# A change to a kernel

A Trainium2 kernel in raw Bass. Each change is traced through the code before it is run; then its result is given, and at the end why.

## The inputs

From the reference program:

~~~python
D_MODEL = 1024
BATCH = 1
SEQ = 1024
DEPTH = 2
DEC_BATCH = 8
DEC_SEQ = 1
PAST_LEN = 8192
PAGE_SIZE = 128
N_MIXERS = 2
N_DN_LAYERS = (DEPTH + 1) // 2
N_S5_LAYERS = DEPTH // 2
DN_QK_HEADS = 8
DN_V_HEADS = 16
DN_HEAD_K = 128
DN_HEAD_V = 128
DN_KEY_DIM = DN_QK_HEADS * DN_HEAD_K
DN_VAL_DIM = DN_V_HEADS * DN_HEAD_V
DN_CONV_DIM = 2 * DN_KEY_DIM + DN_VAL_DIM
DN_CONV_W = 4
DN_CHUNK = 64
DN_IN_DIM = DN_CONV_DIM + DN_VAL_DIM + 2 * DN_V_HEADS
S5_GROUP = 16
S5_GROUPS = D_MODEL // S5_GROUP
S5_STATE = 64
FFN_HIDDEN = -(-(8 * D_MODEL) // (3 * 256)) * 256
EPS = 1e-6
kernel_name = 'hybrid_gdn_s5_decoder_step'
~~~

The reference program's inputs, by name, type and shape:

~~~text
x_prompt: float32 [1, 1024, 1024]
x_sample: float32 [8, 1, 1024]
state_dn_ssm: float32 [1, 8, 16, 128, 128]
state_dn_conv: float32 [1, 8, 3, 4096]
state_s5_re: float32 [1, 8, 64, 64]
state_s5_im: float32 [1, 8, 64, 64]
norm_mix_g: float32 [2, 1024]
norm_ffn_g: float32 [2, 1024]
final_norm_g: float32 [1024]
w_dn_in: float32 [1, 1024, 6176]
dn_conv_w: float32 [1, 4, 4096]
dn_a_log: float32 [1, 16]
dn_dt_bias: float32 [1, 16]
dn_norm_g: float32 [1, 128]
w_dn_out: float32 [1, 2048, 1024]
s5_a_re: float32 [1, 64, 64]
s5_a_im: float32 [1, 64, 64]
s5_log_dt: float32 [1, 64]
s5_b_re: float32 [1, 64, 64, 16]
s5_b_im: float32 [1, 64, 64, 16]
s5_c_re: float32 [1, 64, 16, 64]
s5_c_im: float32 [1, 64, 16, 64]
s5_d: float32 [1, 1024]
w_s5_glu: float32 [1, 1024, 2048]
w_ffn_in: float32 [2, 1024, 5632]
w_ffn_out: float32 [2, 2816, 1024]
~~~

## The kernel

This version passes the check below. Parts that the changes do not touch are left out, as marked.

~~~python
import math
from contextlib import ExitStack
import numpy as np
import concourse.bass as bass
from concourse import mybir
F32 = mybir.dt.float32
F32R = mybir.dt.float32r
ALU = mybir.AluOpType
AF = mybir.ActivationFunctionType
P = 128
D = 1024
KT = D // P
T = 1024
B = 8
N = T + B
NC3 = 3
NB = N // NC3
# ... lines 18 to 20 left out
FT = FF // P
UW = KT * P
# ... lines 23 to 29 left out
NPAIR = 32
PQ = 4
SR = NPAIR // PQ
XC = NBLK + 1 + B
UC = XC + B
NF = FT // 2
UNITS_MIX, UNITS_FFN, UNITS_GLU = 8, 6, 2
N_UNITS = 1 + HQK * UNITS_MIX + 2 * (FT // 2) * UNITS_FFN + KT * UNITS_GLU
def build(nc, dr, plan):
    ctx = ExitStack()
    with ctx:
        def sb(name, shape, dt=F32, c=ctx):
            return c.enter_context(nc.sbuf_tensor(name, shape, dt))
        def sem(name):
            return ctx.enter_context(nc.semaphore(name))
        x = sb("x", [P, KT, N])
        hhi = sb("hhi", [P, KT, N], F32R)
        hlo = sb("hlo", [P, KT, N], F32R)
        wtick = sb("wtick", [P, 2])
        wraw = sb("wraw", [P, 2, UW])
        whi = sb("whi", [P, 2, UW], F32R)
        wlo = sb("wlo", [P, 2, UW], F32R)
        ones = sb("ones", [P, P])
        ident = sb("ident", [P, P])
        gains = sb("gains", [P, 5, KT])
        ps = ctx.enter_context(nc.psum_tensor("ps", [P, 8, 512], F32))
        w_loaded = [sem("w_loaded0"), sem("w_loaded1")]
        w_hi = sem("w_hi")
# ... lines 58 to 64 stand in the diff
        out_conv = sem("out_conv")
        out_sp = sem("out_sp")
        out_state = sem("out_state")
        u_store = [sem(f"u_store{k}") for k in range(KT)]
        inner_in = [sem("inner_in0"), sem("inner_in1")]
        outer_in = [sem("outer_in0"), sem("outer_in1")]
        bc_in = sem("bc_in")
        ee_kept = sem("ee_kept")
        cp_kept = sem("cp_kept")
        wt_kept = sem("wt_kept")
        kk_kept = sem("kk_kept")
        y_store = sem("y_store")
        y_in = sem("y_in")
        s5_out = [sem("s5_out0"), sem("s5_out1")]
        out_y = sem("out_y")
        sems = {"PE": sem("pe_steps"), "ACT": sem("act_steps"), "DVE": sem("dve_steps"), "POOL": sem("pool_steps")}
        class Eng:
            def __init__(self, who, eng):
                self.who, self.e = who, eng
                self.n, self.seen, self.pfx, self.i = 0, {}, "", 0
            def begin(self, phase, i):
                self.i, self.pfx = i, f"{phase}{i}."
            def go(self, ins, *names):
                ins.then_inc(sems[self.who], 1)
                self.n += 1
                for name in names:
                    if name is not None:
                        plan[(self.who, self.pfx + name)] = self.n
                return ins
            def until(self, who, value):
                if value > self.seen.get(who, 0):
                    self.e.wait_ge(sems[who], value)
                    self.seen[who] = value
            def after(self, who, name):
                value = plan.get((who, self.pfx + name))
                if value is None:
                    plan["missing"].add((who, self.pfx + name))
                    value = 1
                self.until(who, value)
            def do(self, ins, *names):
                self.go(ins, *names)
                if self.who != "PE":
                    self.until(self.who, self.n)
# ... lines 108 to 110 left out
            def mark(self):
                self.do(nc.scalar.activation(eps_t[:, 1:2], eps_t[:, 0:1], AF.Copy), "marked")
            def end(self):
                plan[(self.who, self.pfx + "end")] = self.n
            def bank(self, name):
                b = plan.get(("bank", self.pfx + name))
                if b is None:
                    plan["missing"].add(("bank", self.pfx + name))
                    b = 0
                return b
            def meet(self):
                for who in sems:
                    value = plan.get((who, self.pfx + "end"), 0)
                    if value:
                        self.until(who, value)
        unit_base = {}
        ub = 0
        for ph, per, cnt in (("prolog", 1, 1), ("mix", UNITS_MIX, HQK), ("ffn0", UNITS_FFN, FT // 2),
                             ("glu", UNITS_GLU, KT), ("ffn1", UNITS_FFN, FT // 2)):
            unit_base[ph] = (ub, per)
            ub += per * cnt
        assert ub == N_UNITS
        def ffn_units(ph):
            b0 = unit_base[ph][0]
            out = []
            for f in range(NF + 1):
                if f < NF:
# ... lines 138 to 141 left out
        m0 = unit_base["mix"][0]
# ... lines 143 to 147 left out
        stream += [m0 + UNITS_MIX * (HQK - 1) + u for u in (6, 7)] + ffn_units("ffn0")
        stream += list(range(unit_base["glu"][0], unit_base["ffn1"][0])) + ffn_units("ffn1")
        place = {u: k for k, u in enumerate(stream)}
        glu0 = place[unit_base["glu"][0]]
        assert sorted(stream) == list(range(N_UNITS))
        def blk(n):
            return slice(n * NB, (n + 1) * NB)
        def unit(ph, i, u):
            base, per = unit_base[ph]
            return base + i * per + u
# ... lines 158 to 166 stand in the diff
                    w_h = whi[:, s, kt * P:(kt + 1) * P]
                    w_l = wlo[:, s, kt * P:(kt + 1) * P]
                    for w, r in ((w_h, hhi), (w_h, hlo), (w_l, hhi)):
                        ins = nc.tensor.matmul(out, w, r[:, kt, blk(n)], start=k == 0, stop=k == 3 * KT - 1)
# ... lines 171 to 176 stand in the diff
                m = 4 * half + mm
                for n in range(NC3):
                    out = ps[:, bank(m, n), 0:NB]
                    k = 0
                    for kt in range(2):
                        c = kt * 512 + mm * P
                        for w, r in ((whi, rhi), (whi, rlo), (wlo, rhi)):
                            ins = nc.tensor.matmul(out, w[:, s, c:c + P], r[:, kt, blk(n)], start=k == 0, stop=k == 5)
                            k += 1
                    p.go(ins, f"out{m}.{n}")
            plan[("PE", f"unit{u}")] = p.n
        def add_out(v):
            for m in range(KT):
                for n in range(NC3):
                    v.after("PE", f"out{m}.{n}")
                    v.do(nc.vector.tensor_tensor(x[:, m, blk(n)], ps[:, 3 * (m % 2) + n, 0:NB], x[:, m, blk(n)], ALU.add), f"x{m}.{n}")
        def norm_pe(p, banks=0):
            for kt in range(KT):
                p.after("ACT", f"sq{kt}")
                for n in range(NC3):
                    ins = nc.tensor.matmul(ps[:, banks + n, 0:NB], ones[:, :], nsq[:, kt % 2, blk(n)], start=kt == 0, stop=kt == KT - 1)
                p.do(ins, f"ss{kt}")
        LOGEXP = "natural_log_exp_and_others"
        def norm_act(a):
            nc.scalar.preload_act_table_set(LOGEXP)
            for kt in range(KT):
                if kt >= 2:
                    a.after("PE", f"ss{kt - 2}")
                a.do(nc.scalar.activation(nsq[:, kt % 2, :], x[:, kt, :], AF.Square), f"sq{kt}")
            a.after("PE", f"ss{KT - 1}")
# ... lines 207 to 225 stand in the diff
        sc = sb("sc", [P, 5, NPAIR])
        dskip = sb("dskip", [32, KT, PQ])
        R = lambda k: sc[:, kept[k]] if k in kept else tsc[:, k]
        mixc = ctx.enter_context(ExitStack())
        mix = {}
        def m_(name, shape):
            mix[name] = sb(name, shape, F32, mixc)
            return mix[name]
# ... lines 234 to 260 left out
        nsq = qkv[:, 0:2]
        nr = zb[:, 1]
        nh = qkv[:, 2:4]
        ba = zb[:, 0]
# ... lines 265 to 273 stand in the diff
                ins = nc.tensor.transpose(ps[:, 0, c * 32:(c + 1) * 32], ba[0:32, c * P:(c + 1) * P], ident[0:32, 0:32])
            ins = nc.tensor.transpose(ps[0:B, 1, 0:32], ba[0:32, T:N], ident[0:32, 0:32])
            p.do(ins, "bat")
            p.after("DVE", "g")
            nc.tensor.matmul(ps[:, 2, 0:128], upin[:, :], tabs[:, 1].rearrange("p c h -> p (c h)"), start=True, stop=True)
            nc.tensor.matmul(ps[:, 2, 128:256], slow[:, :], tabs[:, 1].rearrange("p c h -> p (c h)"), start=True, stop=True)
# ... lines 280 to 289 stand in the diff
            a.after("DVE", "z")
            a.e.wait_ge(in_par, 16 * 6)
            a.do(nc.scalar.activation(bst[:, 1, :], bst[:, 0, :], AF.Exp, scale=-1.0), "eb")
            a.do(nc.scalar.activation(bst[:, 3, :], bst[:, 3, :], AF.Exp, scale=-1.0), "ez")
            a.do(nc.scalar.activation(bst[:, 5, 0:HV], alog[:, 0, :], AF.Exp), "ea")
            a.do(nc.scalar.activation(R(0), par[:, 2], AF.Exp), "dt")
            a.do(nc.scalar.activation(bst[:, 3, :], bst[:, 3, :], AF.Ln, bias=1.0), "ln")
            a.after("PE", "cum")
            a.do(nc.scalar.activation(tabs[:, 2:5].rearrange("p t c h -> p (t c h)"), ps[:, 2, 0:384], AF.Exp), "tab")
            a.do(nc.scalar.activation(stab[:, 0].rearrange("p h b -> p (h b)"), ps[:, 3, 0:128], AF.Exp), "stab")
            a.after("DVE", "rth")
# ... lines 301 to 307 stand in the diff
            v.e.wait_ge(in_par, 16 * 6)
            for t in range(2):
                src = ps[:, 0, 0:256].rearrange("p (c f) -> p c f", f=32)[:, :, 16 * t:16 * t + 16]
                v.do(V.tensor_copy(bst[:, 2 * t, 0:nb_].rearrange("p (c h) -> p c h", h=HV), src))
# ... lines 312 to 321 left out
            v.after("ACT", "ln")
# ... lines 323 to 360 left out
        def mix_pe(p):
# ... lines 362 to 364 left out
            def use(b, who, name):
                if b in held:
                    p.after(*held[b])
                held[b] = (who, name)
                plan[("bank", p.pfx + name)] = b
                return b
            def take(who, name):
                nonlocal dense
                dense += 1
                return use(DENSE[(dense - 1) % 7], who, name)
# ... lines 375 to 378 left out
            def dense_steps(i, t):
                u = unit("mix", i, t)
                s = wait_weights(p, u)
                for n in range(NC3):
                    b = take("ACT", f"{i}.cv{t}.{n}" if t < 4 else f"{i}.z{t - 4}.{n}")
                    k = 0
                    for kt in range(KT):
                        w_h = whi[:, s, kt * P:(kt + 1) * P]
                        w_l = wlo[:, s, kt * P:(kt + 1) * P]
# ... lines 388 to 399 left out
                p.go(nc.tensor.matmul(ps[:, b, 0:2 * w], ones[:, :], gate_buf(w), start=True, stop=True), g + "ones")
# ... lines 401 to 468 left out
            def slot(i, q, s):
# ... lines 470 to 523 left out
                piece = piece_at(q, s)
# ... lines 525 to 590 left out
        def mix_act(a):
# ... lines 592 to 607 left out
            def root(i, j):
                g = f"{i}."
                for n in range(NC3):
                    a.after("PE", g + f"nk{j}.{n}")
                    a.go(A.activation(sqr[j][:, blk(n)], ps[:, a.bank(g + f"ln{j}.{n}"), 0:NB], AF.Ln, bias=eps_t[:, 0:1]), g + f"ln{j}.{n}")
                a.after("ACT", g + f"ln{j}.{NC3 - 1}")
                a.go(A.activation(sqr[j], sqr[j], AF.Exp, scale=-0.5), g + f"nr{j}")
# ... lines 615 to 644 left out
            def slot(i, q, s):
# ... lines 646 to 650 left out
                if s == 4 and q % 2:
                    k = 2 * i + q // 2 + 1
                    if k < 2 * HQK:
                        a.e.wait_ge(out_state, 16 * k)
                        A.dma_start(S0[:, :, :], dr["sin"][k // 2, :, B * (k % 2):B * (k % 2 + 1)]).then_inc(in_state, 16)
# ... lines 656 to 671 left out
                if h is not None and s == 11:
                    a.after("DVE", f"{i}.snew{h}.1")
                    A.dma_start(dr["sout"][i, :, B * h:B * (h + 1)], S0[:, :, :]).then_inc(out_state, 16)
            def state_out(i):
                a.after("DVE", f"{i}.{NQ - 1}.S{QCH - 1}")
                A.dma_start(dr["sp"][i], S[:, :, :]).then_inc(out_sp, 16)
            A.dma_start(cst[:, :, :, :], dr["cin"][0]).then_inc(in_conv, 16)
            A.dma_start(S0[:, :, :], dr["sin"][0, :, 0:B]).then_inc(in_state, 16)
            for i in range(HQK):
# ... lines 681 to 704 left out
                A.dma_start(dr["cso"][i], cso[:, :, :, :]).then_inc(out_conv, 16)
                A.dma_start(dr["cpo"][i], cpo[:, :, :]).then_inc(out_conv, 16)
                if i + 1 < HQK:
                    A.dma_start(cst[:, :, :, :], dr["cin"][i + 1]).then_inc(in_conv, 16)
# ... lines 709 to 743 left out
        def mix_dve(v):
# ... lines 745 to 859 left out
            def slot(i, q, s):
# ... lines 861 to 863 left out
                piece = piece_at(q, s - 1)
# ... lines 865 to 996 left out
        def rotation(p):
            held = [None] * 8
            turn = 0
            def take(who, name):
                nonlocal turn
                b = turn % 8
                if held[b] is not None:
                    p.after(*held[b])
                held[b] = (who, name)
                plan[("bank", p.pfx + name)] = b
                turn += 1
                return b
            return take
# ... lines 1010 to 1018 stand in the diff
                            project(p, unit(ph, f, 2 * j + 1), lambda n: take("DVE", f"ab{f}.{j}.{n}"), f"u{f}.{j}.")
# ... lines 1020 to 1042 stand in the diff
                    if f < NF:
                        if f >= 2:
                            a.after("PE", f"out{f - 2}.{KT - 1}.{NC3 - 1}")
                        for j in range(2):
                            for n in range(NC3):
                                a.after("PE", f"g{f}.{j}.{n}")
                                if f >= 1:
                                    a.after("DVE", f"ab{f - 1}.{j}.{n}")
                                a.go(nc.scalar.activation(sg[:, j, blk(n)], ps[:, a.bank(f"sg{f}.{j}.{n}"), 0:NB], AF.Silu), f"sg{f}.{j}.{n}")
                            if ph == "ffn0" and j == 0 and 0 <= f - 3 < SR:
                                table_act_drain(a, f - 3)
                            if ph == "ffn0" and j == 1 and f == 0:
                                a.after("DVE", "red")
                                a.go(nc.scalar.activation(tsc[:, 8:10].rearrange("p a b -> p (a b)"), tsc[:, 3:5].rearrange("p a b -> p (a b)"), AF.Sin), "trig")
                            for n in range(NC3):
                                a.after("DVE", f"ab{f}.{j}.{n}")
                                a.go(nc.scalar.activation(ahi[:, f % 2, j, blk(n)], ab[:, j, blk(n)], AF.Copy), f"ahi{f}.{j}.{n}")
# ... lines 1060 to 1069 stand in the diff
                for f in range(NF + 1):
                    if f < NF:
                        side = table_dve(v, f) if ph == "ffn0" else iter(())
                        share = 1400 if f == 0 else 7600 if f == 1 else 4300
                        def aside():
                            left = share
                            while left > 0:
                                left -= next(side, share)
                        for j in range(2):
                            for n in range(NC3):
                                v.after("PE", f"u{f}.{j}.{n}")
                                v.after("ACT", f"sg{f}.{j}.{n}")
                                v.go(V.tensor_tensor(ab[:, j, blk(n)], ps[:, v.bank(f"ab{f}.{j}.{n}"), 0:NB], sg[:, j, blk(n)], ALU.mult), f"ab{f}.{j}.{n}")
                                if n >= 1:
                                    low(f, j, n - 1)
                                if n < NC3 - 1:
                                    aside()
                            low(f, j, NC3 - 1)
                            if j == 0:
                                aside()
                        for _ in side:
# ... lines 1091 to 1100 stand in the diff
        ab = sb("ab", [P, 2, N])
        n_sq, n_r, n_h = sg, sb("n_r", [P, N]), ab
        rf = {"sg": sg, "ab": ab}
        lam = sb("lam", [P, 2, 9, NPAIR])
# ... lines 1105 to 1122 left out
        ahi = f_("ahi", [P, 2, 2, N], F32R)
        alo = f_("alo", [P, 2, 2, N], F32R)
# ... lines 1125 to 1152 left out
        keep_tab = nc.dram_tensor("keep_tab", (SR, P, TABW), F32, kind="Internal").ap()
        keep_ee = nc.dram_tensor("keep_ee", (SR, P, 2, PQ, NBLK), F32, kind="Internal").ap()
        keep_u = nc.dram_tensor("keep_u", (SR, P, STEP, UC), F32, kind="Internal").ap()
        keep_y = nc.dram_tensor("keep_y", (SR, P, STEP, XC), F32, kind="Internal").ap()
# ... lines 1157 to 1301 left out
        def table_act_start(a, f):
# ... lines 1303 to 1310 left out
            if 0 <= r < SR:
                if r:
                    a.after("DVE", f"bp{r - 1}")
                A.dma_start(bq[:, :, :, :], dr["b"][r]).then_inc(bc_in, 16)
                A.dma_start(cq[:, :, :, :], dr["c"][r]).then_inc(bc_in, 16)
# ... lines 1316 to 1330 left out
        def s5_sync(s):
            sp = s.e
            s.begin("s5", 0)
            def inputs(r):
# ... lines 1335 to 1339 left out
                sp.dma_start(tab[o][:, 0:TWT], keep_tab[r, :, 0:TWT]).then_inc(inner_in[o], 16)
                sp.wait_ge(u_store[r], 16)
                sp.dma_start(uu[r % 3][:, :, :], keep_u[r].rearrange("(g c) j n -> (c j) g n", c=G16)).then_inc(inner_in[o], 16)
            def tables(r):
# ... lines 1344 to 1348 left out
                sp.dma_start(tab[o][:, TWT:TABW], keep_tab[r, :, TWT:TABW]).then_inc(outer_in[o], 16)
                sp.dma_start(eel[o][:, :, :, :], keep_ee[r]).then_inc(outer_in[o], 16)
                sp.dma_start(xp[o][:, :, :, NBLK + 1:XC], dr["s5i"][r]).then_inc(outer_in[o], 16)
            def store_u(kt):
                s.after("DVE", f"hs{kt}")
                sp.dma_start(keep_u[kt], hs[:, kt % 3]).then_inc(u_store[kt], 16)
            for who in ("PE", "ACT", "DVE"):
                s.until(who, plan.get((who, "ffn00.end"), 1))
            sp.wait_ge(ee_kept, 16 * SR)
            sp.wait_ge(cp_kept, 16 * SR)
            sp.wait_ge(wt_kept, 16 * SR)
            sp.wait_ge(kk_kept, 32 * STEP * SR)
# ... lines 1361 to 1366 left out
            for kt in range(KT):
                sp.wait_ge(u_store[kt], 16)
            inputs(1)
            tables(1)
            for r in range(SR):
# ... lines 1372 to 1374 left out
                for j in range(STEP):
                    sp.dma_start(keep_y[r].rearrange("(g c) j n -> j c g n", c=G16)[j], yg[G16 * j:G16 * (j + 1), :, :]).then_inc(y_store, 16)
# ... lines 1377 to 1379 left out
                sp.dma_start(dr["s5o"][r], sto[r % 2][:, :, :, :]).then_inc(s5_out[r % 2], 16)
# ... lines 1381 to 1383 left out
                sp.wait_ge(y_store, 16 * STEP * (r + 1))
                sp.dma_start(yl, keep_y[r].rearrange("p j n -> p (j n)")).then_inc(y_in, 16)
        def s5_pool(g):
# ... lines 1387 to 1390 left out
            g.e.wait_ge(ee_kept, 16 * SR)
            g.e.wait_ge(cp_kept, 16 * SR)
            g.e.wait_ge(wt_kept, 16 * SR)
            g.e.wait_ge(kk_kept, 32 * STEP * SR)
# ... lines 1395 to 1397 left out
            for r in range(SR):
# ... lines 1399 to 1403 left out
                if r >= 2:
                    g.e.wait_ge(s5_out[o], 16 * (r // 2))
# ... lines 1406 to 1423 left out
        def s5_dve(v):
# ... lines 1425 to 1471 left out
        def s5_pe(p):
# ... lines 1473 to 1507 left out
        def s5_act(a):
            A = nc.scalar
            norm_act(a)
            def inner(r):
# ... lines 1512 to 1515 left out
                for c in range(2):
                    a.after("PE", f"vv{r}.{c}")
                    for p0, p1 in ((0, 3), (3, PQ)):
                        a.go(A.activation(vv[:, c, p0:p1], ps[:, 2 * c + p0 // 3, 0:(p1 - p0) * UC].rearrange("p (a b) -> p a b", b=UC), AF.Copy), f"vv{r}")
# ... lines 1520 to 1531 left out
            def high(r):
                a.e.wait_ge(y_in, 16 * (r + 1))
                yt = yl3[:, :, 0:NBLK].rearrange("p j c -> p c j")
                a.go(A.activation(hhi[:, r, 0:T].rearrange("p (c j) -> p c j", j=STEP), yt, AF.Copy))
                a.do(A.activation(hhi[:, r, T:N], yl3[:, 0, NBLK + 1:XC], AF.Copy), f"hi{r}")
            inner(0)
            for r in range(SR):
                if r + 1 < SR:
# ... lines 1540 to 1543 left out
            high(SR - 1)
        def glu_pe(p):
            free = [None] * 8
            k = 0
            def take(drain):
                nonlocal k
                b = k % 8
                if free[b] is not None:
                    p.after(*free[b])
                free[b] = drain
                k += 1
                return b
            for m in range(KT):
                project(p, unit("glu", m, 0), lambda n: take(("DVE", f"ab{m}.{n}")), f"a{m}.")
                project(p, unit("glu", m, 1), lambda n: take(("ACT", f"sig{m}.{n}")), f"b{m}.")
        def glu_act(a):
            k = 3
            for m in range(KT):
                for n in range(NC3):
# ... lines 1563 to 1565 left out
                    a.go(nc.scalar.activation(rf["sg"][:, 0, blk(n)], ps[:, k % 8, 0:NB], AF.Sigmoid), f"sig{m}.{n}")
                    k += 1
                k += 3
        def glu_dve(v):
            V = nc.vector
            k = 0
            for m in range(KT):
                for n in range(NC3):
                    v.after("ACT", f"sig{m}.{n}")
                    if m >= 1:
                        v.after("DVE", f"x{m - 1}.{n}")
                    v.go(V.tensor_tensor(rf["ab"][:, 0, blk(n)], ps[:, k % 8, 0:NB], rf["sg"][:, 0, blk(n)], ALU.mult), f"ab{m}.{n}")
                    k += 1
                k += 3
# ... lines 1580 to 1591 stand in the diff
        def program(who, eng, table):
            nonlocal nsq, nr, nh
            E = Eng(who, eng)
            for ph, cnt in PH:
                if ph == "prolog":
                    nsq, nr, nh = base_nrm
                else:
                    nsq, nr, nh = n_sq, n_r, n_h
                for i in range(cnt):
                    E.begin(ph, i)
                    table[ph](E)
                    E.end()
                    E.meet()
        @block.sync
        def _(sp):
# ... lines 1607 to 1613 stand in the diff
                        sp.wait_ge(w_split, k - 1)
                    sp.dma_start(wraw[:, k % 2, :], dr["w"][stream[k]]).then_inc(w_loaded[k % 2], 16)
            weights(0, glu0 + 4)
            s5_sync(Eng("SP", sp))
            weights(glu0 + 4, N_UNITS)
        @block.gpsimd
        def _(pool):
            G = nc.gpsimd
            G.memset(ones[:, :], 1.0)
            G.memset(wtick[:, :], 0.0)
            G.memset(eps_t[:, 0:1], EPS).then_inc(const_ready, 1)
# ... lines 1625 to 1629 left out
            select(ident[:, :], ones[:, :], [[-1, P]], 0, 1, ALU.is_equal)
            select(upin[:, :], ones[:, :], [[1, P]], 0, -1)
            select(incl[:, :], incl[:, :], [[1, P]], 0, -1, fill=-30000.0)
            select(slow[:, :], ones[:, :], [[-1, P]], -1, 1).then_inc(const_ready, 1)
# ... lines 1634 to 1651 left out
            G.memset(eps_t[:, 2:3], 0.0).then_inc(const_ready, 1)
            def split(k0, k1):
                for k in range(k0, k1):
                    slot = k % 2
                    pool.wait_ge(w_loaded[slot], 16 * (k // 2 + 1))
                    if k >= 2:
                        pool.wait_ge(sems["PE"], plan.get(("PE", f"unit{stream[k - 2]}"), 1))
                    G.tensor_tensor(wtick[:, 1:2], wtick[:, 0:1], wtick[:, 0:1], ALU.add)
                    G.tensor_copy(whi[:, slot, :], wraw[:, slot, :]).then_inc(w_hi, 1)
                    pool.wait_ge(w_hi, k + 1)
                    G.tensor_tensor(wlo[:, slot, :], wraw[:, slot, :], whi[:, slot, :].bitcast(F32), ALU.subtract).then_inc(w_split, 1)
# ... lines 1663 to 1688 stand in the diff
        @block.tensor
        def _(pe):
            program("PE", pe, pe_t)
def _shapes():
    return {
        "x": (P, KT, N), "w": (N_UNITS, P, UW), "gains": (P, 5, KT), "alog": (P, 2, HV), "cw": (P, HQK, 4, CONVW),
        "ng": (P, 1), "cin": (HQK, P, 4, 3, B), "sin": (HQK, P, 2 * B, P), "par": (P, 3, NPAIR),
        "b": (SR, P, 2, PQ, G16), "c": (SR, P, 2, PQ, G16), "s5i": (SR, P, 2, PQ, B), "d": (P, KT),
    }, {
        "y": (P, KT, N), "sp": (HQK, P, 2, P), "sout": (HQK, P, 2 * B, P), "cpo": (HQK, P, 4, 3),
        "cso": (HQK, P, 4, 3, B), "s5o": (SR, P, 2, PQ, 1 + B),
    }
def program(nc, plan):
    ins, outs = _shapes()
    dr = {k: nc.dram_tensor("in_" + k, s, F32, kind="ExternalInput").ap() for k, s in ins.items()}
    dr |= {k: nc.dram_tensor("out_" + k, s, F32, kind="ExternalOutput").ap() for k, s in outs.items()}
    dr |= {k: nc.dram_tensor("scr_" + k, (D, N), F32, kind="Internal").ap() for k in ("us", "ys")}
    build(nc, dr, plan)
def kernel(**inp):
    import concourse.bacc as _bacc
    from concourse.bass_utils import run_bass_kernel_spmd as _run
    I = {k: np.asarray(v) for k, v in inp.items()}
    A = {}
# ... lines 1712 to 1715 left out
    def out_unit(w, k, half):
        return w[k * P:(k + 2) * P, half * 512:(half + 1) * 512].reshape(2, P, 512).transpose(1, 0, 2).reshape(P, UW)
    wi, wo = I["w_dn_in"][0], I["w_dn_out"][0]
    kd, vd = HQK * P, HV * P
    ba = np.zeros((D, P), np.float32)
    ba[:, 0:2 * HV] = wi[:, 2 * kd + 2 * vd:]
    units = [proj_unit(ba, 0)]
    for g in range(HQK):
        for c in (kd + g * P, g * P, 2 * kd + 2 * g * P, 2 * kd + (2 * g + 1) * P, 2 * kd + vd + 2 * g * P, 2 * kd + vd + (2 * g + 1) * P):
            units.append(proj_unit(wi, c))
        units += [out_unit(wo, 2 * g, 0), out_unit(wo, 2 * g, 1)]
    def ffn(l):
        w1, w2 = I["w_ffn_in"][l], I["w_ffn_out"][l]
        for f in range(0, FT, 2):
            for j in range(2):
                units.append(proj_unit(w1, (f + j) * P))
                units.append(proj_unit(w1, FF + (f + j) * P))
            units.extend([out_unit(w2, f, 0), out_unit(w2, f, 1)])
    ffn(0)
    for m in range(KT):
        units.append(proj_unit(I["w_s5_glu"][0], m * P))
        units.append(proj_unit(I["w_s5_glu"][0], D + m * P))
    ffn(1)
    A["w"] = np.stack(units)
    nm, nf = I["norm_mix_g"], I["norm_ffn_g"]
    A["gains"] = np.stack([nm[0], nf[0], nm[1], nf[1], I["final_norm_g"]]).reshape(5, KT, P).transpose(2, 0, 1)
# ... lines 1742 to 1752 left out
    def rounds(re, im):
        t = np.stack([gp(re), gp(im)], 1)
        return t.reshape(P, 2, SR, PQ, t.shape[-1]).transpose(2, 0, 1, 3, 4)
# ... lines 1756 to 1761 left out
    plan = {}
    for _ in range(2):
# ... lines 1764 to 1787 left out
~~~

## The check

Each version is built for the chip and then run in the instruction-level simulator with its race detector on. The run must end, and the outputs must be finite and agree with the reference within bounds. A version can fail by a data race, a semaphore race, a deadlock, NaN or inf, wrong values, a read of memory that it has not written, or a refusal by the build. The simulator fills memory that was never written with NaN and refuses most reads of bytes that still belong to an earlier tile.

## Change 1, to the kernel above

~~~diff
--- before.py
+++ after.py
@@ -58,7 +58,7 @@
         w_split = sem("w_split")
         lev_done = sem("lev_done")
         const_ready = sem("const_ready")
-        in_x = sem("in_x")
+        in_x = [sem(f"in_x{n}") for n in range(NC3)]
         in_par = sem("in_par")
         in_conv = sem("in_conv")
         in_state = sem("in_state")
@@ -158,9 +158,11 @@
         def wait_weights(p, u):
             p.e.wait_ge(w_split, place[u] + 1)
             return place[u] % 2
-        def project(p, u, bank, name):
+        def project(p, u, bank, name, ready=None):
             s = wait_weights(p, u)
             for n in range(NC3):
+                if ready is not None:
+                    ready(n)
                 out = ps[:, bank(n), 0:NB]
                 k = 0
                 for kt in range(KT):
@@ -171,6 +173,21 @@
                         k += 1
                 p.go(ins, f"{name}{n}")
             plan[("PE", f"unit{u}")] = p.n
+        def project_pair(p, units, banks, names, ready):
+            at = [wait_weights(p, u) for u in units]
+            for n in range(NC3):
+                ready(n)
+                for u, s, bank, name in zip(units, at, banks, names):
+                    out = ps[:, bank(n), 0:NB]
+                    k = 0
+                    for kt in range(KT):
+                        w_h = whi[:, s, kt * P:(kt + 1) * P]
+                        w_l = wlo[:, s, kt * P:(kt + 1) * P]
+                        for w, r in ((w_h, hhi), (w_h, hlo), (w_l, hhi)):
+                            ins = nc.tensor.matmul(out, w, r[:, kt, blk(n)], start=k == 0, stop=k == 3 * KT - 1)
+                            k += 1
+                    p.go(ins, f"{name}{n}")
+                    plan[("PE", f"unit{u}")] = p.n
         def project_out(p, u, half, rhi, rlo, bank):
             s = wait_weights(p, u)
             for mm in range(4):
@@ -207,19 +224,69 @@
             for n in range(NC3):
                 a.do(nc.scalar.activation(nr[:, blk(n)], ps[:, n, 0:NB], AF.Ln, bias=eps_t[:, 0:1], scale=1.0 / D))
             a.do(nc.scalar.activation(nr[:, :], nr[:, :], AF.Exp, scale=-0.5), "rms")
-        def norm_hi(a):
+        RING = 6
+        def ring(buf, k):
+            return buf[:, :, :].rearrange("p a n -> p (a n)")[:, k % RING * NB:(k % RING + 1) * NB]
+        def square_by(n, kt, last=False):
+            if last:
+                return "DVE" if n == 2 and kt % 2 else "ACT"
+            return "DVE" if (n == 0 and kt % 2) or (n == 1 and kt < 4) else "ACT"
+        def sums(p, n, bank, last=False):
+            w = "f" if last else ""
+            b = bank("ACT", w + f"ln{n}")
             for kt in range(KT):
-                a.after("DVE", f"h{kt}")
-                a.do(nc.scalar.activation(hhi[:, kt, :], nh[:, kt % 2, :], AF.Copy), f"hi{kt}")
-        def norm_dve(v, gi):
+                p.after(square_by(n, kt, last), w + f"sq{n}.{kt}")
+                p.go(nc.tensor.matmul(ps[:, b, 0:NB], ones[:, :], ring(nsq, KT * n + kt), start=kt == 0, stop=kt == KT - 1), w + f"ss{n}.{kt}")
+        def square(e, n, kt, ready=None, last=False):
+            w = "f" if last else ""
+            k = KT * n + kt
+            if k >= RING:
+                e.after("PE", w + f"ss{(k - RING) // KT}.{(k - RING) % KT}")
+            if ready is not None:
+                ready(n, kt)
+            if e.who == "ACT":
+                e.go(nc.scalar.activation(ring(nsq, k), x[:, kt, blk(n)], AF.Square), w + f"sq{n}.{kt}")
+            else:
+                e.go(nc.vector.tensor_tensor(ring(nsq, k), x[:, kt, blk(n)], x[:, kt, blk(n)], ALU.mult), w + f"sq{n}.{kt}")
+        def root(a, n, last=False):
+            w = "f" if last else ""
+            a.after("PE", w + f"ss{n}.{KT - 1}")
+            a.do(nc.scalar.activation(nr[:, blk(n)], ps[:, a.bank(w + f"ln{n}"), 0:NB], AF.Ln, bias=eps_t[:, 0:1], scale=1.0 / D), w + f"ln{n}")
+            a.do(nc.scalar.activation(nr[:, blk(n)], nr[:, blk(n)], AF.Exp, scale=-0.5), w + f"rms{n}")
+        def norm_blocks_act(a, ready=None):
+            nc.scalar.preload_act_table_set(LOGEXP)
+            mine = [(n, kt) for n in range(NC3) for kt in range(KT) if square_by(n, kt) == "ACT"]
+            ahead = [s for s in mine if KT * s[0] + s[1] < KT + RING]
+            rest = mine[len(ahead):]
+            for n, kt in ahead:
+                square(a, n, kt, ready)
+            for n in range(NC3):
+                root(a, n)
+                for kt in range(KT):
+                    a.after("DVE", f"h{n}.{kt}")
+                    a.go(nc.scalar.activation(hhi[:, kt, blk(n)], ring(nh, KT * n + kt), AF.Copy), f"hi{n}.{kt}")
+                    if rest and (n == 0 or kt < 2):
+                        square(a, *rest.pop(0), ready)
+        def norm_blocks_dve(v, gi, ready=None):
+            V = nc.vector
+            for n in range(2):
+                for kt in range(KT):
+                    if square_by(n, kt) == "DVE":
+                        square(v, n, kt, ready)
             v.e.wait_ge(in_par, 16 * 6)
-            v.after("ACT", "rms")
-            for kt in range(KT + 1):
-                if kt < KT:
-                    v.do(nc.vector.scalar_tensor_tensor(nh[:, kt % 2, :], x[:, kt, :], gains[:, gi, kt:kt + 1], nr[:, :], ALU.mult, ALU.mult), f"h{kt}")
-                if kt >= 1:
-                    v.after("ACT", f"hi{kt - 1}")
-                    v.do(nc.vector.tensor_tensor(hlo[:, kt - 1, :], nh[:, (kt - 1) % 2, :], hhi[:, kt - 1, :].bitcast(F32), ALU.subtract), f"lo{kt - 1}")
+            for k in range(NC3 * KT + 2):
+                n, kt = divmod(k, KT)
+                if n < NC3:
+                    if k >= RING:
+                        v.after("DVE", f"lo{(k - RING) // KT}.{(k - RING) % KT}")
+                    v.after("ACT", f"rms{n}")
+                    v.go(V.scalar_tensor_tensor(ring(nh, k), x[:, kt, blk(n)], gains[:, gi, kt:kt + 1], nr[:, blk(n)], ALU.mult, ALU.mult), f"h{n}.{kt}")
+                if k >= 2:
+                    n, kt = divmod(k - 2, KT)
+                    v.after("ACT", f"hi{n}.{kt}")
+                    v.go(V.tensor_tensor(hlo[:, kt, blk(n)], ring(nh, k - 2), hhi[:, kt, blk(n)].bitcast(F32), ALU.subtract), f"lo{n}.{kt}")
+        def normed(p, n):
+            p.after("DVE", f"lo{n}.{KT - 1}")
         eps_t = sb("eps_t", [P, 4])
         par = sb("par", [P, 3, NPAIR])
         kept = {0: 0, 1: 1, 2: 2, 7: 3, 19: 4}
@@ -265,9 +332,12 @@
         bst = dwork[:, 0:8].rearrange("p a b c -> p a (b c)")
         def pro_pe(p):
             p.e.wait_ge(const_ready, 1)
-            norm_pe(p)
-            p.after("DVE", f"lo{KT - 1}")
-            project(p, unit("prolog", 0, 0), lambda n: 3 + n, "ba")
+            def low_bank(who, name):
+                plan[("bank", p.pfx + name)] = int(name[-1])
+                return int(name[-1])
+            for n in range(NC3):
+                sums(p, n, low_bank)
+            project(p, unit("prolog", 0, 0), lambda n: 3 + n, "ba", lambda n: normed(p, n))
             p.after("ACT", "ba")
             p.e.wait_ge(const_ready, 6)
             for c in range(KT):
@@ -280,10 +350,8 @@
             nc.tensor.matmul(ps[:, 2, 256:384], ones[:, :], tabs[:, 1].rearrange("p c h -> p (c h)"), start=True, stop=True)
             p.do(nc.tensor.matmul(ps[:, 3, 0:256], ones[0:B, :], bst[0:B, 7, 0:256], start=True, stop=True), "cum")
         def pro_act(a):
-            a.e.wait_ge(in_x, 16)
             a.e.wait_ge(const_ready, 1)
-            norm_act(a)
-            norm_hi(a)
+            norm_blocks_act(a, lambda n, kt: a.e.wait_ge(in_x[n], 16) if kt == 0 or (n, kt) == (1, 4) else None)
             for n in range(NC3):
                 a.after("PE", f"ba{n}")
                 a.do(nc.scalar.activation(ba[:, blk(n)], ps[:, 3 + n, 0:NB], AF.Copy), "ba")
@@ -301,7 +369,7 @@
             a.do(nc.scalar.activation(R(7), R(1), AF.Exp))
             a.do(nc.scalar.activation(R(19), R(1), AF.Exp, scale=float(STEP)), "m8")
         def pro_dve(v):
-            norm_dve(v, 0)
+            norm_blocks_dve(v, 0, lambda n, kt: v.e.wait_ge(in_x[n], 16) if (n, kt) in ((0, 1), (1, 0)) else None)
             V = nc.vector
             v.after("PE", "bat")
             nb_ = KT * HV
@@ -1010,9 +1078,17 @@
         def ffn_pe(ph):
             def body(p):
                 take = rotation(p)
+                sums(p, 0, take)
+                sums(p, 1, take)
+                def block_ready(n):
+                    if n == 1:
+                        sums(p, 2, take)
+                    normed(p, n)
                 for f in range(NF + 1):
                     if f < NF:
-                        for j in range(2):
+                        if f == 0:
+                            project_pair(p, (unit(ph, 0, 0), unit(ph, 0, 1)), (lambda n: take("ACT", f"sg0.0.{n}"), lambda n: take("DVE", f"ab0.0.{n}")), ("g0.0.", "u0.0."), block_ready)
+                        for j in range(1 if f == 0 else 0, 2):
                             project(p, unit(ph, f, 2 * j), lambda n: take("ACT", f"sg{f}.{j}.{n}"), f"g{f}.{j}.")
                             if ph == "ffn0" and j == 0 and 0 <= f - 3 < SR:
                                 table_pe(p, f - 3, take)
@@ -1020,23 +1096,36 @@
                     if f >= 1:
                         e = f - 1
                         p.after("DVE", f"alo{e}.1.{NC3 - 1}")
-                        for half in range(2):
-                            s = wait_weights(p, unit(ph, e, 4 + half))
-                            for mm in range(4):
-                                m = 4 * half + mm
+                        def piece(m, n):
+                            s = wait_weights(p, unit(ph, e, 4 + m // 4))
+                            out = ps[:, take("DVE", f"x{e}.{m}.{n}"), 0:NB]
+                            q = 0
+                            for kt in range(2):
+                                c = kt * 512 + m % 4 * P
+                                for w, r in ((whi, ahi), (whi, alo), (wlo, ahi)):
+                                    ins = nc.tensor.matmul(out, w[:, s, c:c + P], r[:, e % 2, kt, blk(n)], start=q == 0, stop=q == 5)
+                                    q += 1
+                            p.go(ins, f"out{e}.{m}.{n}")
+                            if n == NC3 - 1:
+                                plan[("PE", f"unit{unit(ph, e, 4 + m // 4)}")] = p.n
+                        if ph == "ffn1" and f == NF:
+                            for n in range(NC3):
+                                for m in range(KT):
+                                    piece(m, n)
+                                if n:
+                                    sums(p, n - 1, take, True)
+                            sums(p, NC3 - 1, take, True)
+                        else:
+                            for m in range(KT):
                                 for n in range(NC3):
-                                    out = ps[:, take("DVE", f"x{e}.{m}.{n}"), 0:NB]
-                                    q = 0
-                                    for kt in range(2):
-                                        c = kt * 512 + mm * P
-                                        for w, r in ((whi, ahi), (whi, alo), (wlo, ahi)):
-                                            ins = nc.tensor.matmul(out, w[:, s, c:c + P], r[:, e % 2, kt, blk(n)], start=q == 0, stop=q == 5)
-                                            q += 1
-                                    p.go(ins, f"out{e}.{m}.{n}")
-                            plan[("PE", f"unit{unit(ph, e, 4 + half)}")] = p.n
+                                    piece(m, n)
             return body
+        def store_y(a, n, k0, k1):
+            a.after("DVE", f"y{n}.{k1 - 1}")
+            nc.scalar.dma_start(dr["y"][:, k0:k1, blk(n)], x[:, k0:k1, blk(n)]).then_inc(out_y, 16)
         def ffn_act(ph):
             def body(a):
+                norm_blocks_act(a)
                 for f in range(NF + 1):
                     if ph == "ffn0":
                         table_act_start(a, f)
@@ -1060,10 +1149,29 @@
                         if ph == "ffn0" and 0 <= f - 2 < SR:
                             a.after("DVE", f"ee{f - 2}")
                             nc.scalar.dma_start(keep_ee[f - 2], ee[:, :, :, :]).then_inc(ee_kept, 16)
+                if ph == "ffn1":
+                    nc.scalar.preload_act_table_set(LOGEXP)
+                    added = lambda n, kt: a.after("DVE", f"x{NF - 1}.{kt}.{n}")
+                    mine = [(n, kt) for n in range(NC3) for kt in range(KT) if square_by(n, kt, True) == "ACT"]
+                    for n, kt in mine[:KT + RING]:
+                        square(a, n, kt, added, True)
+                    root(a, 0, True)
+                    for n, kt in mine[KT + RING:]:
+                        square(a, n, kt, added, True)
+                    root(a, 1, True)
+                    store_y(a, 0, 0, KT)
+                    root(a, 2, True)
+                    store_y(a, 1, 0, KT)
+                    store_y(a, 2, 0, KT // 2)
+                    store_y(a, 2, KT // 2, KT)
+                    a.e.wait_ge(out_y, 16 * 4)
+                    for k in range(2):
+                        a.e.wait_ge(s5_out[k], 16 * SR // 2)
             return body
         def ffn_dve(ph):
             def body(v):
                 V = nc.vector
+                norm_blocks_dve(v, 1 if ph == "ffn0" else 3)
                 def low(f, j, n):
                     v.after("ACT", f"ahi{f}.{j}.{n}")
                     v.go(V.tensor_tensor(alo[:, f % 2, j, blk(n)], ab[:, j, blk(n)], ahi[:, f % 2, j, blk(n)].bitcast(F32), ALU.subtract), f"alo{f}.{j}.{n}")
@@ -1091,10 +1199,19 @@
                             pass
                     if f >= 1:
                         e = f - 1
-                        for m in range(KT):
-                            for n in range(NC3):
-                                v.after("PE", f"out{e}.{m}.{n}")
-                                v.go(V.tensor_tensor(x[:, m, blk(n)], ps[:, v.bank(f"x{e}.{m}.{n}"), 0:NB], x[:, m, blk(n)], ALU.add), f"x{e}.{m}.{n}")
+                        ends = ph == "ffn1" and f == NF
+                        for m, n in ([(m, n) for n in range(NC3) for m in range(KT)] if ends else [(m, n) for m in range(KT) for n in range(NC3)]):
+                            v.after("PE", f"out{e}.{m}.{n}")
+                            v.go(V.tensor_tensor(x[:, m, blk(n)], ps[:, v.bank(f"x{e}.{m}.{n}"), 0:NB], x[:, m, blk(n)], ALU.add), f"x{e}.{m}.{n}")
+                if ph == "ffn1":
+                    added = lambda n, kt: v.after("DVE", f"x{NF - 1}.{kt}.{n}")
+                    for kt in range(1, KT, 2):
+                        square(v, NC3 - 1, kt, added, True)
+                    for n in range(NC3):
+                        v.after("ACT", f"frms{n}")
+                        for kt in range(KT):
+                            v.after("DVE", f"x{NF - 1}.{kt}.{n}")
+                            v.go(V.scalar_tensor_tensor(x[:, kt, blk(n)], x[:, kt, blk(n)], gains[:, 4, kt:kt + 1], nr[:, blk(n)], ALU.mult, ALU.mult), f"y{n}.{kt}")
             return body
         mixc.close()
         sg = sb("sg", [P, 2, N])
@@ -1580,12 +1697,7 @@
                 for n in range(NC3):
                     v.after("DVE", f"ab{m}.{n}")
                     v.go(V.tensor_tensor(x[:, m, blk(n)], x[:, m, blk(n)], rf["ab"][:, 0, blk(n)], ALU.add), f"x{m}.{n}")
-        def fin_dve(v):
-            V = nc.vector
-            v.after("ACT", "rms")
-            for kt in range(KT):
-                v.do(V.scalar_tensor_tensor(x[:, kt, :], x[:, kt, :], gains[:, 4, kt:kt + 1], nr[:, :], ALU.mult, ALU.mult), f"y{kt}")
-        PH = [("prolog", 1), ("mix", 1), ("n1", 1), ("ffn0", 1), ("s5", 1), ("glu", 1), ("n3", 1), ("ffn1", 1), ("fin", 1)]
+        PH = [("prolog", 1), ("mix", 1), ("ffn0", 1), ("s5", 1), ("glu", 1), ("ffn1", 1)]
         nothing = lambda e: None
         base_nrm = (nsq, nr, nh)
         block = ctx.enter_context(nc.Block())
@@ -1607,7 +1719,8 @@
             for k, (dst, src) in enumerate(((gains, "gains"), (alog, "alog"), (cw, "cw"), (ng, "ng"), (par, "par"))):
                 sp.dma_start(dst[tuple([slice(None)] * len(dst.shape))], dr[src]).then_inc(in_par, 16)
             sp.dma_start(dskip[:, :, :], dr["d"].rearrange("(q m) k -> m k q", m=32), allow_slow_non_contiguous=True).then_inc(in_par, 16)
-            sp.dma_start(x[:, :, :], dr["x"]).then_inc(in_x, 16)
+            for n in range(NC3):
+                sp.dma_start(x[:, :, blk(n)], dr["x"][:, :, blk(n)]).then_inc(in_x[n], 16)
             def weights(k0, k1):
                 for k in range(k0, k1):
                     if k >= 2:
@@ -1663,26 +1776,12 @@
             split(0, glu0 + 2)
             s5_pool(Eng("POOL", pool))
             split(glu0 + 2, N_UNITS)
-        act_t = {"prolog": pro_act, "mix": mix_act, "n1": lambda a: (norm_act(a), norm_hi(a)), "ffn0": ffn_act("ffn0"), "s5": s5_act, "glu": glu_act, "n3": lambda a: (norm_act(a), norm_hi(a)), "ffn1": ffn_act("ffn1"), "fin": norm_act}
-        dve_t = {"prolog": pro_dve, "mix": mix_dve, "n1": lambda v: norm_dve(v, 1), "ffn0": ffn_dve("ffn0"), "s5": s5_dve, "glu": glu_dve, "n3": lambda v: norm_dve(v, 3), "ffn1": ffn_dve("ffn1"), "fin": fin_dve}
-        pe_t = {"prolog": pro_pe, "mix": mix_pe, "n1": norm_pe, "ffn0": ffn_pe("ffn0"), "s5": s5_pe, "glu": glu_pe, "n3": norm_pe, "ffn1": ffn_pe("ffn1"), "fin": norm_pe}
-        def with_dma(ph, fn):
-            def body(a):
-                A = nc.scalar
-                if ph == "fin":
-                    fn(a)
-                    for kt in range(KT):
-                        a.after("DVE", f"y{kt}")
-                        A.dma_start(dr["y"][:, kt], x[:, kt, :]).then_inc(out_y, 16)
-                    a.e.wait_ge(out_y, 16 * KT)
-                    for k in range(2):
-                        a.e.wait_ge(s5_out[k], 16 * SR // 2)
-                else:
-                    fn(a)
-            return body
+        act_t = {"prolog": pro_act, "mix": mix_act, "ffn0": ffn_act("ffn0"), "s5": s5_act, "glu": glu_act, "ffn1": ffn_act("ffn1")}
+        dve_t = {"prolog": pro_dve, "mix": mix_dve, "ffn0": ffn_dve("ffn0"), "s5": s5_dve, "glu": glu_dve, "ffn1": ffn_dve("ffn1")}
+        pe_t = {"prolog": pro_pe, "mix": mix_pe, "ffn0": ffn_pe("ffn0"), "s5": s5_pe, "glu": glu_pe, "ffn1": ffn_pe("ffn1")}
         @block.scalar
         def _(act):
-            program("ACT", act, {ph: with_dma(ph, act_t[ph]) for ph, _ in PH})
+            program("ACT", act, act_t)
         @block.vector
         def _(dve):
             program("DVE", dve, dve_t)
~~~

### Trace

1. Hunks in order:
   - `in_x` becomes three semaphores.
   - `project` gains `ready`. `project_pair` interleaves two weight units per block.
   - The norm is rewritten over a ring of 6 block slots in `nsq` and `nh`: `sums`, `square`, `root`, `norm_blocks_act`, `norm_blocks_dve`.
   - The prolog takes banks 0-2 for the sums and 3-5 for `ba`.
   - `ffn_pe` runs its norm inside the phase through `rotation`, and `ffn1` ends block by block with the final norm.
   - `ffn_act` and `ffn_dve` gain the norm, the final norm and `store_y`.
   - `fin_dve`, phases n1, n3 and fin, and `with_dma` go.
   - The x load becomes three DMAs.

2. Ring size. N = 1032 and NB = 344, so two rows hold 2064 = 6*344 elements. Slot 5 ends exactly at 2064. `qkv[:, 0:2]`, `qkv[:, 2:4]`, `sg` and `ab` all have that shape.

3. Input waits. Is every x block waited for before it is read?
   - ACT squares are k = 0,2,4,6,12..23 and DVE squares are k = 1,3,5,7,8..11.
   - ACT waits `in_x[0]` at (0,0), `in_x[1]` at (1,4) and `in_x[2]` at (2,0).
   - DVE waits `in_x[0]` at (0,1) and `in_x[1]` at (1,0).
   - DVE reads block 2 only in `h2.*`, after `rms2`. That value follows `ss2.7`, then `sq2.0`, then ACT's wait on `in_x[2]`.
   
   Each semaphore has one DMA of 16, so the counts are unambiguous.

4. nsq ring. Square k waits `ss` of k-6, and that matmul waited for the square it read, whichever engine made it. Slot reuse between ACT and DVE is therefore ordered.

5. nh ring. `h` k waits `lo` k-6. `lo` waits `hi`, which is ACT's read of the same slot. At k = 6 the wait is on `lo0.0`, issued at k = 2. PE's `normed(n)` waits only on `lo{n}.7`, but the DVE count covers the earlier `lo`, and each of those follows its `hi`. Both `hhi` and `hlo` are covered.

6. Does the FFN norm deadlock, given that `sums(p, 2)` sits after block 0's matmuls?
   - ACT `ahead` is k = 0,2,4,6,12,13. The last waits `ss0.7`, which needs DVE's k = 7, and that needs only `ss0.1`.
   - After `root(a, 0)`, the eight `hi0` copies interleave with squares 14..21. Square 21 needs `ss` 15 = `ss1.7`, which is in `sums(p, 1)`. It reads square 15, already issued.
   - `root(a, 1)` follows. DVE k = 8 needs `rms1`, then k = 9 gives `lo0.7`. PE passes `normed(0)`, runs g and u of block 0, and enters `sums(p, 2)`.
   - ACT after `hi1.0` issues square 22, which waits `ss2.0`. PE reaches that because `lo0.7` needs nothing of square 22. Square 23 waits `ss2.1`, which reads square 17.
   - `root(a, 2)` gets `ss2.7`; then `lo1.7` and `lo2.7` follow.
   
   No cycle remains. The prolog issues all sums first, so it is easier.

7. PSUM in the FFN. Banks are ln0:0, ln1:1, g0:2, u0:3, ln2:4, g1:5, u1:6, g2:7. Then u2 takes 0, after `("ACT","ln0")`. The j = 1 gate takes 1 after `ln1`. `root` names its Ln instruction `ln{n}`, so the release point is the read itself. No two engines meet in one bank. In the prolog, banks 0-2 are read before `ba` is written, and PE's transposes into 0 and 1 follow `p.after("ACT", "ba")`.

8. Weights for the pair. The two units are the first FFN entries, used in the order gate then up. They are adjacent in the stream by the consumption order and occupy both slots. Lines 138 to 141 that build `ffn_units` are left out. The split of k+1 waits only for unit k-1, which is in mix or glu and has finished. Each unit's `plan` value is last set at n = 2, so neither slot is overwritten early. The next split waits for `g0.0.2`.

9. Handover of sg and ab from norm to FFN without a `meet`.
   - ACT's first Silu into sg follows `root(a, 2)`, hence `ss2.7`, hence every read of the nsq ring.
   - For ab, DVE writes `ab0.0.0` into ring slot 0, last read by `lo` k = 18. Is this ordered on DVE itself, given plain `go`? DVE waits for `sg0.0.0`. ACT had waited for `h2.7`, whose count includes `lo` up to k = 20. Slots 0, 1 and 2 (k = 18, 19, 20) are covered.
   - Slots 3-5 (k = 21..23) are written for j = 1, after DVE waited `u0.0.2`. PE issued that after `lo2.7`.
   
   The handover holds by waits.

10. Last FFN trip (FF = 2816, FT = 22, NF = 11, e = 10). `piece` runs n outer, with both output units resident as the last two stream entries. `plan` for each ends at (3,2) and (7,2). DVE's `ends` list has the same n-outer order. Each bank is looked up by name, so the order cannot misdirect a read.

11. Final norm deadlock check.
   - ACT `mine[:14]` is k = 0..13. k = 6 waits `fss0.0`, issued after the block 1 pieces, which depend only on DVE adds. k = 13 waits `fss0.7`.
   - If `sums(0)` takes bank b, the eight block 2 pieces take b+1..b+7 and then b, waiting for `fln0`. ACT reaches `root(a, 0)` before needing anything from `sums(1)`.
   - The remaining ACT squares are k = 14,15,16,18,20,22. They need `fss` 8,9,10,12,14,16. `fss` 16 = `fss2.0` reads k = 16, already made.
   - DVE squares k = 17,19,21,23 need `fss` 11,13,15,17; `fss` 17 reads k = 17.
   
   All of it advances.

12. Final memory order. sg slots are overwritten by squares after waiting `x10.kt.n`, a DVE count beyond all reads of sg by `ab10.*`. The y write in place on x waits `frms{n}`, after all squares of that block. DVE's own squares of block 2 are behind `fss2.7`. `store_y` waits the last y of its range. Four DMAs give 64, equal to `16 * 4`, and only the total is waited on. The `s5_out` waits moved over intact.

13. Removed phases. n1 and n3 supplied a `meet` on each side; mix/ffn0 and glu/ffn1 still meet. SP's wait uses `ffn00.end`, which still exists. The s5 phase keeps `norm_act`, which is still defined. `norm_hi` and `norm_dve` have no printed caller left. Whether left-out lines name them or `n10.end` cannot be seen.

14. Legality. New DVE squares read x twice at the same start quadrant, in SBUF. Ln, Exp and Square were already issued under the LOGEXP preload. Matmul width is 344, below 512. PSUM is read by ACT and DVE only. Only two more semaphores are used. SBUF is unchanged.

15. No fault was found. The riskiest new access is DVE writing `ab` over the nh ring. The line that closes it is `v.after("ACT", f"sg{f}.{j}.{n}")`, through ACT's `a.after("DVE", f"h{n}.{kt}")`, with `u0.0.2` for the upper slots. The forecast is a pass, with remaining doubt in the left-out lines.

Verdict before the run: it passes the check (chance of passing: 86 in 100).

### Result

The version passed the check. It also gave the right result on a Trainium2 chip.

## Why change 1 passed

A near version failed with a semaphore race:

~~~text
SemaphoreRace: DVE (I-5918) waits for semaphore $106 in_x >= 16, which can be met by SP (I-58) (incremented it to 16) and also by SP (I-60) (incremented it to 48): on hardware the wait may pass after either.
~~~

From that version to this one:

~~~diff
--- before.py
+++ after.py
@@ -59,5 +59,5 @@
         lev_done = sem("lev_done")
         const_ready = sem("const_ready")
-        in_x = sem("in_x")
+        in_x = [sem(f"in_x{n}") for n in range(NC3)]
         in_par = sem("in_par")
         in_conv = sem("in_conv")
@@ -352,5 +352,5 @@
         def pro_act(a):
             a.e.wait_ge(const_ready, 1)
-            norm_blocks_act(a, lambda n, kt: a.e.wait_ge(in_x, 16 * (n + 1)) if kt == 0 or (n, kt) == (1, 4) else None)
+            norm_blocks_act(a, lambda n, kt: a.e.wait_ge(in_x[n], 16) if kt == 0 or (n, kt) == (1, 4) else None)
             for n in range(NC3):
                 a.after("PE", f"ba{n}")
@@ -370,5 +370,5 @@
             a.do(nc.scalar.activation(R(19), R(1), AF.Exp, scale=float(STEP)), "m8")
         def pro_dve(v):
-            norm_blocks_dve(v, 0, lambda n, kt: v.e.wait_ge(in_x, 16 * (n + 1)) if (n, kt) in ((0, 1), (1, 0)) else None)
+            norm_blocks_dve(v, 0, lambda n, kt: v.e.wait_ge(in_x[n], 16) if (n, kt) in ((0, 1), (1, 0)) else None)
             V = nc.vector
             v.after("PE", "bat")
@@ -1082,7 +1082,7 @@
                 sums(p, 1, take)
                 def block_ready(n):
-                    normed(p, n)
                     if n == 1:
                         sums(p, 2, take)
+                    normed(p, n)
                 for f in range(NF + 1):
                     if f < NF:
@@ -1721,5 +1721,5 @@
             sp.dma_start(dskip[:, :, :], dr["d"].rearrange("(q m) k -> m k q", m=32), allow_slow_non_contiguous=True).then_inc(in_par, 16)
             for n in range(NC3):
-                sp.dma_start(x[:, :, blk(n)], dr["x"][:, :, blk(n)]).then_inc(in_x, 16)
+                sp.dma_start(x[:, :, blk(n)], dr["x"][:, :, blk(n)]).then_inc(in_x[n], 16)
             def weights(k0, k1):
                 for k in range(k0, k1):
~~~

The riskiest place is the input of `x`, now three DMAs. The version holds because each block has its own semaphore: `.then_inc(in_x[n], 16)` is the only increment of `in_x[n]`, and both engines wait for `in_x[n], 16`.

The near version sent all three DMAs to one `in_x` and had DVE wait for `16 * (n + 1)`. Its message names a wait `in_x >= 16` that SP (I-58), to 16, or SP (I-60), to 48, can meet. The rule comes from the message. The Trainium skill's DMA page agrees: engine completions of a later DMA can fill the count before the earlier one has landed, so each in-flight buffer needs its own semaphore.

The other changed line is the order in `block_ready`. With `normed(p, n)` first, PE would wait for `lo1.7`. ACT, after `hi1.0`, would wait for `ss2.0` before square 22. That matmul comes from the `sums(p, 2, take)` PE had not reached. A deadlock is likely (not run, since the race was reported). The passing order issues those sums first.

The trace in hindsight. The forecast was right. Step 3 decided it: one DMA of 16 per semaphore. Step 6 closed the other risk, recounted: `ahead` holds six squares, the next eight are k = 14 to 21, and square 22 needs `ss2.0`, which PE issues after only `lo0.7`.

Steps 8 and 10 rested partly on the left-out lines of `ffn_units` for the placing of weight units. Step 13 left open whether unseen lines name the removed helpers or `n10.end`. The pass shows none of these fails in the simulator, and the chip gave the right result too.

To carry over. When one load is split into several DMAs, check that no wait for a partial count rests on a semaphore they share, unless each increment it does not count is ordered after the wait or after the increments it counts. When a norm moves inside a matmul phase, check that PE issues the sums another engine needs before PE waits on that engine's later output.
